# A change to a kernel

A Trainium2 kernel in Tile for eight cores. Each change is traced through the code before it is run; then its result is given, and at the end why.

## The inputs

From the reference program:

~~~python
D_MODEL = 1024
BATCH = 1
SEQ = 256
DEPTH = 2
CHUNK = 64
QBLK = 128
N_ATTN_HEADS = 8
ATTN_HEAD_DIM = 64
N_IDX_HEADS = 8
IDX_HEAD_DIM = 64
TOPK_MAX = 256
N_GLA_HEADS = 4
GLA_HEAD_K = 64
GLA_HEAD_V = 128
GLA_GATE_RANK = 16
GLA_GATE_TAU = 16.0
D_FF = 2816
PLE_DIM = 256
EPS = 1e-6
ATTN_W = N_ATTN_HEADS * ATTN_HEAD_DIM
IDX_Q_W = N_IDX_HEADS * IDX_HEAD_DIM
GLA_K_W = N_GLA_HEADS * GLA_HEAD_K
GLA_V_W = N_GLA_HEADS * GLA_HEAD_V
SPLIT_SIZES = (ATTN_W, ATTN_W, ATTN_W, IDX_Q_W, IDX_HEAD_DIM, N_IDX_HEADS,
               GLA_K_W, GLA_K_W, GLA_V_W, GLA_V_W, GLA_GATE_RANK, D_MODEL, D_MODEL)
W_IN = 5720
kernel_name = "hybrid_dsa_gla_macaron_ple"
_drawn_inputs = setup_float32
def setup_float32(seed: int = 0) -> dict:
    key = jax.random.key(0)
    ks = jax.random.split(key, 24)
    nrm = lambda k, shape, fan: jax.random.normal(k, shape, jnp.float32) * (fan ** -0.5)
    gain = lambda k, shape: 1.0 + 0.01 * jax.random.normal(k, shape, jnp.float32)
    L = DEPTH
    return {
        "x": jax.random.normal(ks[0], (BATCH, SEQ, D_MODEL), jnp.float32),
        "p": jax.random.normal(ks[1], (DEPTH, BATCH, SEQ, PLE_DIM), jnp.float32),
        "w_in": nrm(ks[2], (L, D_MODEL, W_IN), D_MODEL),
        "gla_gate_w2": nrm(ks[3], (L, GLA_GATE_RANK, GLA_K_W), GLA_GATE_RANK),
        "gla_gate_b": 0.1 * jax.random.normal(ks[4], (L, GLA_K_W), jnp.float32),
        "gla_norm": gain(ks[5], (L, GLA_HEAD_V)),
        "w_branch_a": nrm(ks[6], (L, ATTN_W, D_MODEL), ATTN_W),
        "w_branch_b": nrm(ks[7], (L, GLA_V_W, D_MODEL), GLA_V_W),
        "w_out": nrm(ks[8], (L, D_MODEL, D_MODEL), D_MODEL),
        "norm_ff1": gain(ks[9], (L, D_MODEL)),
        "norm_mix": gain(ks[10], (L, D_MODEL)),
        "norm_ff2": gain(ks[11], (L, D_MODEL)),
        "norm_ple": gain(ks[12], (L, D_MODEL)),
        "ff1_w_gate": nrm(ks[13], (L, D_MODEL, D_FF), D_MODEL),
        "ff1_w_up": nrm(ks[14], (L, D_MODEL, D_FF), D_MODEL),
        "ff1_w_down": nrm(ks[15], (L, D_FF, D_MODEL), D_FF),
        "ff2_w_gate": nrm(ks[16], (L, D_MODEL, D_FF), D_MODEL),
        "ff2_w_up": nrm(ks[17], (L, D_MODEL, D_FF), D_MODEL),
        "ff2_w_down": nrm(ks[18], (L, D_FF, D_MODEL), D_FF),
        "ple_w_proj": nrm(ks[19], (L, PLE_DIM, D_MODEL), PLE_DIM),
        "ple_w_gate": nrm(ks[20], (L, D_MODEL, D_MODEL), D_MODEL),
        "norm_final": gain(ks[21], (D_MODEL,)),
    }
def setup_float32(seed=0):
    import zlib
    import numpy as np
    out = dict(_drawn_inputs(seed))
    spreads = {}
    factors = {'gla_gate_b': 3.043,
     'gla_norm': 8.0,
     'norm_ff1': 4.909,
     'norm_mix': 3.511,
     'norm_ff2': 8.0,
     'norm_ple': 8.0,
     'norm_final': 5.49}
    for name, (base, spread) in spreads.items():
        noise = np.random.default_rng([zlib.crc32(name.encode()), seed]).standard_normal(out[name].shape)
        drawn = base * np.exp(spread * noise) if base else spread * noise
        out[name] = __import__('jax').numpy.asarray(drawn.astype(out[name].dtype))
    for name, factor in factors.items():
        out[name] = (out[name] * factor).astype(out[name].dtype)
    return out
def setup_inputs():
    return {k: jnp.asarray(v).astype(jnp.bfloat16) for k, v in setup_float32(0).items()}
~~~

## The kernel

This version passes the check below. Parts that the changes do not touch are left out, as marked.

~~~python
import ml_dtypes
import numpy as np
import concourse.bass as bass
from concourse import mybir
BF = mybir.dt.bfloat16
FP = mybir.dt.float16
F32 = mybir.dt.float32
I32 = mybir.dt.int32
AF = mybir.ActivationFunctionType
OP = mybir.AluOpType
AX = mybir.AxisListType
G = [list(range(8))]
ALL = ("core_a", "core_b", "hbm")
L, S, D, R8, NR = 2, 256, 1024, 8, 32
FT = D // 128
DFF = 352
KT = ((0, 128), (128, 128), (256, 96))
EPS = 1e-6
NEG = -1.0e30
INADM = -2.0e30
O_AQ, O_AK, O_AV, O_IQ, O_IK, O_IW = 0, 512, 1024, 1536, 2048, 2112
O_GQ, O_GK, O_GV, O_GR, O_GA, O_MA, O_MB = 2120, 2376, 2632, 3144, 3656, 3672, 4696
# ... lines 23 to 59 left out
def kernel(tc, ins, outs):
# ... lines 61 to 67 left out
    with tc.sbuf_pool(name="const", bufs=1) as cp, tc.sbuf_pool(name="wts", bufs=2) as wp, \
            tc.sbuf_pool(name="act", bufs=1) as ap, tc.psum_pool(name="ps", bufs=7) as pp, tc.psum_pool(name="wps", bufs=1) as wpp:
        def ps(name):
            return pp.tile([128, 512], F32, name=name, tag="ps")
        def T(shape, dt, name, bufs=None):
            return ap.tile(shape, dt, name=name, tag=name, **({"bufs": bufs} if bufs else {}))
        xrow = cp.tile([32, D], BF, name="xrow")
        xall = wp.tile([128, 2, D], BF, name="xall", tag="pg", bufs=1)
        for i in range(2):
            nc.sync.dma_start(out=xall[:, i, :], in_=ins["x"][0, 128 * i:128 * i + 128, :])
        idb = cp.tile([128, 128], BF, name="idb")
# ... lines 79 to 81 left out
        NV = 4 * L + 1
        grow1 = cp.tile([L * 8, 128], BF, name="grow1")
# ... lines 84 to 87 left out
        def want(key, shape, bufs, parts):
            def alloc():
                if key not in Wt:
                    Wt[key] = wp.tile(shape, BF, name=key[0] + "_t", tag=key[0] if key[0] not in ("g1", "g2") else "g", bufs=bufs)
                return Wt[key]
            for fn in parts:
                queue.append((key, alloc, fn))
        def pump(anchor, n):
            for _ in range(min(n, len(queue))):
                _, alloc, fn = queue.pop(0)
                last[0] = anchor
                t = alloc()
                for d in fn(t):
                    if anchor is not None:
                        tc.add_manual_dep(d.ins, anchor.ins.name, mybir.DependencyInfo(
                            mybir.DependencyClass.Sync, mybir.DependencyReason.DATA), reason="pace")
        last = [None]
        def W(key):
            while any(q[0] == key for q in queue):
                pump(last[0], 1)
            return Wt[key]
        def kp(ap_):
            return ap_.rearrange("(k p) f -> p k f", p=128)
        def ff_gu(l, f):
            def half(nm, off, k0):
                def fn(t):
                    return [nc.sync.dma_start(out=t[:, k0:k0 + 4, off:off + DFF],
                                              in_=kp(ins[f"{f}_w_{nm}"][l, :, :])[:, k0:k0 + 4, :])]
                return fn
            want(("gu", l, f), [128, 8, 2 * DFF], 3,
                 [half("gate", 0, 0), half("gate", 0, 4), half("up", DFF, 0), half("up", DFF, 4)])
        def ff_dn(l, f):
            src = ins[f"{f}_w_down"]
            want(("dn", l, f), [128, 3, D], 2, [
                lambda t: [nc.sync.dma_start(out=t[:, 0, :], in_=src[l, 0:128, :])],
                lambda t: [nc.sync.dma_start(out=t[:, 1, :], in_=src[l, 128:256, :])],
                lambda t: [nc.sync.dma_start(out=t[0:96, 2, :], in_=src[l, 256:352, :])]])
        def mix_idx(l):
            w = ins["w_in"]
            want(("wik", l), [128, 8, 136], 2, [lambda t: [
                nc.sync.dma_start(out=t[:, :, 64:136], in_=kp(w[l, :, O_IK:O_IK + 72]))]])
            want(("wiq", l), [128, 8, 512], 2, [
                (lambda k: lambda t: [nc.sync.dma_start(out=t[:, k:k + 4, :], in_=kp(w[l, :, O_IQ:O_IQ + 512])[:, k:k + 4, :])])(k)
                for k in (0, 4)])
        def mix_own(l):
            w = ins["w_in"]
            def cols(off, n, at, mul=None):
                m = n if mul is None else mul
                def fn(t):
                    return [nc.sync.dma_start(out=t[:, :, at:at + n], in_=kp(w[l, :, bass.ds(off, n)]))]
                return fn
# ... lines 139 to 153 left out
        def mix_out(l):
            want(("wo", l), [128, D], 2, [lambda t: [nc.sync.dma_start(out=t[:], in_=ins["w_out"][l, :, :])]])
        def ple(l):
            want(("pw", l), [128, 2, D], 1, [lambda t: [
                nc.sync.dma_start(out=t[:], in_=kp(ins["ple_w_proj"][l, :, :]))]])
            want(("pg", l), [128, 8, D], 1, [
                (lambda k: lambda t: [nc.sync.dma_start(out=t[:, k, :], in_=ins["ple_w_gate"][l, 128 * k:128 * k + 128, :])])(k)
                for k in range(8)])
# ... lines 162 to 173 left out
        epst = cp.tile([128, 1], F32, name="epst")
        nc.vector.memset(epst[:], EPS)
        one16 = cp.tile([128, 64], FP, name="one16")
        nc.vector.memset(one16[:], 1.0)
        mhalf = cp.tile([128, 2], F32, name="mhalf")
        nc.gpsimd.memset(mhalf[:], -0.5)
        pwarm = wpp.tile([128, 512], F32, name="pwarm")
        onesw = cp.tile([128, 512], BF, name="onesw")
        nc.vector.memset(onesw[:], 1.0 / D)
        onesm = onesw[:, 0:128]
        nrow = cp.tile([32, 128], BF, name="nrow")
        nc.vector.memset(nrow[:], 0.0)
        w2 = cp.tile([33, L, 64], BF, name="w2")
        nc.vector.memset(w2[:], 0.0)
        grow2 = cp.tile([(NV - L) * 8, 128], BF, name="grow2")
# ... lines 189 to 193 left out
        id16 = cp.tile([128, 128], FP, name="id16")
# ... lines 195 to 197 left out
        idf = cp.tile([128, 128], F32, name="idf")
        c16 = cp.tile([128, 640], FP, name="c16")
        csel = cp.tile([128, 48], FP, name="csel")
        adm = cp.tile([32, 256], BF, name="adm")
        gaT = cp.tile([33, S], FP, name="gaT")
        nc.gpsimd.memset(gaT[:], 0.0)
        nc.gpsimd.memset(gaT[32:33, :], 1.0)
        prow = cp.tile([32, L, 256], BF, name="prow")
        idn = cp.tile([32, 32], BF, name="idn")
        gnT = cp.tile([128, 32], F32, name="gnT")
        pT = cp.tile([128, 2 * L, NR], BF, name="pT")
        causal, sel16, bmask = c16[:, 512:640], csel[:, 0:32], csel[:, 32:48]
        def late_loads(anchor):
            pump(anchor, 3)
            dep(nc.sync.dma_start(out=csel[:], in_=dsel[:, :]), anchor)
        def later_loads(anchor):
            dep(nc.sync.dma_start(out=c16[:], in_=d16[:, :]), anchor)
            dep(nc.sync.dma_start(out=adm[:], in_=dadm[bass.ds(pid, 1), :, :].rearrange("o p f -> (o p) f")), anchor)
            dep(nc.sync.dma_start(out=w2[0:16, :, :], in_=ins["gla_gate_w2"][:, :, :].rearrange("l k f -> k l f")), anchor)
            dep(nc.sync.dma_start(out=w2[32:33, :, :], in_=ins["gla_gate_b"][:, :].rearrange("(o l) f -> o l f", o=1)), anchor)
        def last_loads(anchor):
            dep(nc.sync.dma_start(out=prow[:], in_=ins["p"][:, 0, :, :].rearrange("l r f -> r l f")), anchor)
        def dep(d, anchor):
            tc.add_manual_dep(d.ins, anchor.ins.name, mybir.DependencyInfo(
                mybir.DependencyClass.Sync, mybir.DependencyReason.DATA), reason="pace")
        with tc.manual_schedule(engines={mybir.EngineType.PE, mybir.EngineType.Activation, mybir.EngineType.DVE, mybir.EngineType.Pool}):
            for _ in range(4):
                nc.tensor.matmul(pwarm[:], onesm, onesw[:], start=True, stop=True)
            gp1 = pp.tile([128, 1024], BF, name="gp", tag="ps")
            nc.tensor.transpose(gp1[:, 0:L * 8], grow1[:], idb[0:L * 8, 0:L * 8])
            gains = cp.tile([128, NV, 8], F32, name="gains")
            nc.vector.tensor_copy(gains[:, 0:L].rearrange("p a b -> p (a b)"), gp1[:, 0:L * 8])
            xts = []
            for i in range(2):
                for j in range(2):
                    xt = pp.tile([128, 1024], BF, name="xt", tag="ps")
# ... lines 234 to 237 left out
            for j in range(2):
                xp = pp.tile([128, 1024], BF, name="xp", tag="ps")
# ... lines 240 to 242 left out
            def setup_gains():
                gp2 = pp.tile([128, 1024], BF, name="gp", tag="ps")
                n2 = (NV - L) * 8
                nc.tensor.transpose(gp2[:, 0:n2], grow2[:], idb[0:n2, 0:n2])
                nc.tensor.transpose(gp2[:, 128:160], nrow[:], idb[0:32, 0:32])
                nc.vector.tensor_copy(gains[:, L:].rearrange("p a b -> p (a b)"), gp2[:, 0:n2])
                nc.vector.tensor_scalar(gnT[:], gp2[:, 128:160], 0.5, None, OP.mult)
            def setup_rest():
                nc.vector.tensor_scalar(idn[:], idb[0:32, 0:32], NEG, None, OP.mult)
            def setup_p():
                ppp = pp.tile([128, 1024], BF, name="ppp", tag="ps")
                for k in range(2 * L):
                    nc.tensor.transpose(ppp[:, k * NR:(k + 1) * NR], prow[:, k // 2, (k % 2) * 128:(k % 2 + 1) * 128], idb[0:32, 0:32])
                nc.vector.tensor_copy(pT[:].rearrange("p a b -> p (a b)"), ppp[:, 0:2 * L * NR])
            XT = [128, 4, NR]
            PCS = ((0, 4), (4, 2), (6, 2))
            def flat(t):
                return t[:].rearrange("p a b -> p (a b)")
            def warm(n):
                for _ in range(n):
                    nc.tensor.matmul(pwarm[:], onesm, onesw[:], start=True, stop=True)
            cur = {}
            def scales(gi, irs=None):
                g2 = T([128, FT, NR], F32, "g2")
                nc.gpsimd.tensor_tensor(g2[:], gains[:, gi].unsqueeze(2).to_broadcast([128, FT, NR]),
                                        cur["rs"][:].unsqueeze(1).to_broadcast([128, FT, NR]), OP.mult)
                cur["g2"] = g2
                cur["irs"] = irs or inv_scale(cur["rs"])[0]
            def row_scale(xs, fill):
                sqs = [T(XT, BF, f"sq{j}") for j in range(2)]
                for j in range(2):
                    nc.scalar.activation(flat(sqs[j]), xs[j], AF.Square)
                fill()
                ss = ps("ss")
                for j in range(2):
                    for k in range(4):
                        nc.tensor.matmul(ss[:, 0:NR], onesm, sqs[j][:, k, :], start=(j + k == 0), stop=(j * 4 + k == FT - 1))
                return finish_scale(ss)
            def finish_scale(ss, root=False):
                rs = T([128, NR], F32, "rs", 2)
                if root:
# ... lines 284 to 290 left out
                cur["ln"] = nc.scalar.activation(ln[:], ss[:, 0:NR], AF.Ln, bias=epst[:, 0:1])
                nc.scalar.activation(rs[:], ln[:], AF.Exp, scale=-0.5)
                return rs
            def inv_scale(rs):
                irs = T([128, NR], F32, "irs", 2)
                a = nc.vector.reciprocal(irs[:], rs[:])
                return irs, a
            def norm(ys, scale_first=False, fill=None, split=False, root=False):
                xg = [T(XT, FP, f"xg{j}") for j in range(2)]
                sq = [T(XT, BF, f"sq{j}") for j in range(2)]
                def gain(j):
                    y3 = ys[j].rearrange("p (a b) -> p a b", b=NR)
                    for a, b in ((0, 2), (2, 4)) if split and j == 0 else ((0, 4),):
                        nc.vector.tensor_tensor(xg[j][:, a:b], y3[:, a:b], cur["g2"][:, 4 * j + a:4 * j + b], OP.mult)
                def square(j):
                    nc.scalar.activation(flat(sq[j]), ys[j], AF.Square)
                for j in range(2):
                    for fn in ((square, gain) if scale_first else (gain, square)):
                        fn(j)
                ss = ps("ss")
# ... lines 311 to 318 left out
            def factor(rs):
                f = T([128, NR], F32, "f")
                a = nc.vector.tensor_tensor(f[:], rs[:], cur["irs"][:], OP.mult)
                cur["rs"] = rs
                return f, a
            def keep(ys):
                xn = []
                for j in range(2):
                    t = T([128, 128], F32, f"x{j}", 2)
                    nc.vector.tensor_copy(t[:], ys[j])
                    xn.append(t)
                return xn
            class Block:
                def __init__(self, tiles, reduce):
                    self.n = len(PCS) if reduce else 0
                    self.red = [T([128, R8, n * NR], FP, f"red{j}", 2) for j, (_, n) in enumerate(PCS)] if reduce else []
                    self.dst = [t[:] for t in self.red] + tiles
                    self.cm = tc.collective(replica_groups=G, shared_outs=self.dst, sems=len(self.dst))
                    self.cc = self.cm.__enter__()
                def put(self, i, src, **kw):
                    inc = self.cc.remote_dma_broadcast_einops(self.dst[i], src, remote_sem=self.cc.sems[i], **kw)
                    self.cc.wait_inc(self.cc.sems[i], inc, acquire=[self.dst[i]])
                def send(self, i, src):
                    self.put(self.n + i, src, repeat="R p f -> S p R f")
                def scatter(self, j, src):
                    self.put(j, src, rearrange="R p S f -> S p R f")
                def close(self):
                    self.cm.__exit__(None, None, None)
            def ff_bufs():
                st = {"hT": [T([128, R8, n, NR], FP, f"hF{j}", 2) for j, n in enumerate((2, 2, 4))], "fall": T([128, R8, NR], F32, "fall", 2)}
                return st, [t[:].rearrange("p a b c -> p a (b c)") for t in st["hT"]] + [st["fall"][:]]
            def mix_bufs():
                st = {"hT": [T([128, R8, n, NR], FP, f"hF{j}", 2) for j, n in enumerate((2, 2, 4))], "ik": T([128, R8, NR], F32, "ik"),
                      "mall": T([32, R8, 256], BF, "mall"), "oall": [T([128, R8, 128], FP, f"oall{b}") for b in range(2)],
                      "oaall": [T([64, R8, 128], FP, f"oaall{b}") for b in range(2)]}
                h = [t[:].rearrange("p a b c -> p a (b c)") for t in st["hT"]]
                return st, [h[0], st["ik"][:], h[2], st["mall"][:], st["oall"][0][H], st["oaall"][1][:], h[1],
                            st["oall"][1][H], st["oaall"][0][:]]
            def end_bufs():
                ts = [wp.tile([32, R8, 256], BF, name="ofin", tag=t, bufs=n) for t, n in (("pg", 1), ("gu", 3), ("gu", 3), ("gu", 3))]
                return {"out": ts}, [t[:] for t in ts]
            H = slice(64, 128)
            def advance(bufs):
                cur["blk"].close()
                cur["st"], tiles = bufs()
                cur["blk"] = Block(tiles, True)
            def reduce_rows(emit, xs, us, filler=None, nwarm=0):
# ... lines 366 to 378 left out
                for f0, n in PCS:
                    c = slice((f0 % 4) * NR, (f0 % 4 + n) * NR)
                    nc.tensor.matmul(ys[f0 // 4][:, c], idf[:], xs[f0 // 4][:, c], start=(f0 % 4 == 0), stop=False, skip_group_check=True)
                if filler:
                    filler()
                warm(nwarm)
                for j, (f0, n) in enumerate(PCS):
                    c0 = (f0 % 4) * NR
                    for r in range(R8):
                        nc.tensor.matmul(ys[f0 // 4][:, c0:c0 + n * NR], id16[:], dst[j][:, r, :], start=False, stop=(r == R8 - 1),
                                         skip_group_check=True)
                seen = T([128, 16], F32, "wsel")
                for j in range(len(PCS)):
                    nc.gpsimd.tensor_copy(seen[0:32, j:j + 1], dst[j][0:32, 0, 0:1])
                return [y[:, 0:128] for y in ys]
            def evac(dst, pst, f0, nf, scale, eng):
                o = dst[:, :, f0:f0 + nf, :].rearrange("p s k r -> p k s r")
                i = pst[:, 0:nf * 256].rearrange("p (k s r) -> p k s r", k=nf, s=R8)
                for k in range(nf):
                    if eng == "act":
                        a = nc.scalar.activation(o[:, k], i[:, k], AF.Copy, scale=scale)
                    else:
                        a = nc.vector.tensor_scalar(o[:, k], i[:, k], scale, None, OP.mult)
                return a
            GROUPS = (((0, 2, "dve"), (2, 2, "act")), ((0, 1, "dve"), (1, 1, "act")), ((0, 1, "dve"), (1, 1, "act")))
            def partial(j, mm, scale):
                src = T([128, R8, PCS[j][1], NR], FP, f"asrc{j}")
                psts = [ps("pd") for _ in GROUPS[j]]
# ... lines 407 to 411 left out
                for b, kk, ft in pieces:
                    mm(psts[b][:, kk * 256:(kk + 1) * 256], ft, (2,) if j == 0 else (0, 1, 2), kk == 0)
                    f0, nf, eng = GROUPS[j][b]
                    if kk == nf - 1:
                        a = evac(src, psts[b], f0, nf, scale, eng)
                return src, a
            def v3(t, n=256):
                return t[:, 0:n].rearrange("p (a b) -> p a b", b=NR)
            def ffn(l, f, ys, us, us2, gnext, bufs, nwarm, first=False, filler=None):
                gu = W(("gu", l, f))
                pt = {}
                def mms(w_, c, half, ks=None):
                    c0, cn = KT[c]
                    if (w_, c) not in pt:
                        pt[w_, c] = ps("pgu")
                    for k in ks or range(4 * half, 4 * half + 4):
                        nc.tensor.matmul(o3(pt[w_, c])[0:cn], gu[:, k, w_ * DFF + c0:w_ * DFF + c0 + cn], rhs(k),
                                         start=(k == 0), stop=(k == FT - 1))
                if first:
                    hall = wp.tile([128, 2, 4, S], FP, name="hall", tag="pw", bufs=1)
                    hF = [hall[:, j] for j in range(2)]
                    def evac_x(i, j, act):
                        o, x4 = hF[j][:, :, 128 * i:128 * i + 128], xts[2 * i + j][:, 0:512].rearrange("p (a b) -> p a b", a=4)
                        if act:
                            for k in range(4):
                                nc.scalar.activation(o[:, k], x4[:, k], AF.Copy, scale=gains[:, l, 4 * j + k:4 * j + k + 1])
                        else:
                            return nc.vector.tensor_tensor(o, x4, gains[:, l, 4 * j:4 * j + 4].unsqueeze(2).to_broadcast([128, 4, 128]),
                                                           OP.mult)
                    evac_x(0, 0, False)
                    evac_x(0, 1, True)
                    evac_x(1, 0, False)
                    evac_x(1, 1, False)
                    rhs = lambda k: hF[k // 4][:, k % 4, :]
                    o3 = lambda t: t[:, 0:256]
                    def early():
                        mms(0, 0, 0)
                        mms(0, 1, 0)
# ... lines 450 to 453 left out
                    fop = cur["ln"]
                else:
                    xg, rs = norm(ys, split=True)
                    fr, fop = factor(rs)
                blk, fall = cur["blk"], cur["st"]["fall"]
                if first:
                    blk.send(0, fr[:])
                    late_loads(fop)
                else:
                    hT = cur["st"]["hT"]
                    for i, (j, a, b) in enumerate(((0, 0, 2), (0, 2, 4), (1, 0, 4))):
                        blk.send(i, xg[j][:, a:b].rearrange("p a b -> p (a b)"))
                    blk.send(3, fr[:])
                    rhs = lambda k: hT[k // 2][:, :, k % 2, :] if k < 4 else hT[2][:, :, k - 4, :]
                    o3 = v3
                pump(fop, us)
# ... lines 470 to 480 left out
                def gate(c, whole=True):
                    cn = KT[c][1]
                    sg = T([128, S], F32, f"sg{c}")
                    nc.vector.tensor_tensor(sg[0:cn, :], pt[0, c][0:cn, 0:256], fa[0:cn, :], OP.mult)
                    nc.scalar.activation(sg[0:cn, :], sg[0:cn, :], AF.Silu)
                    if whole:
                        nc.vector.tensor_tensor(sg[0:cn, :], sg[0:cn, :], fa[0:cn, :], OP.mult)
                    return sg
                def up(c, sg):
                    cn = KT[c][1]
                    nc.vector.scalar_tensor_tensor(aT[0:cn, c, :], pt[1, c][0:cn, 0:256], 1.0 / 16, sg[0:cn, :], OP.mult, OP.mult)
                if first:
                    mms(0, 2, 0)
                    for c in range(3):
                        mms(0, c, 1)
                    sgs = [gate(c, False) for c in range(3)]
                    for c in range(3):
                        cn = KT[c][1]
# ... lines 499 to 502 left out
                        if c == 0:
                            setup_gains()
                            scales(gnext, irs)
                else:
                    for ks in ((0, 1), (2, 3), (4, 5, 6, 7)):
                        mms(0, 0, 0, ks)
# ... lines 509 to 514 left out
                    for half in range(2):
                        mms(0, 2, half)
                    sg2 = gate(2, False)
                    for half in range(2):
                        mms(1, 1, half)
# ... lines 520 to 524 left out
                    up(2, sg2)
                nc.scalar.preload_act_table_set("natural_log_exp_and_others" if f == "ff1" else "sqrt_and_others")
                dn = W(("dn", l, f))
                if f == "ff1":
                    wik = W(("wik", l))
                    nc.gpsimd.tensor_copy(wik[:, :, 0:64], wik[:, :, 64:128])
                def mm(o, ft, cs, first):
                    for c in cs:
                        cn = KT[c][1]
                        nc.tensor.matmul(o, dn[0:cn, c, ft * 128:(ft + 1) * 128], aT[0:cn, c, :], start=(c == 0 and first),
                                         stop=(c == 2), skip_group_check=True)
# ... lines 536 to 538 left out
            def mixer(l, ys):
# ... lines 540 to 544 left out
                def fill(j, xg):
                    if j == 0:
                        warm(1)
                    else:
                        for k in range(4):
                            nc.tensor.matmul(pik[:, 0:NR], wik[:, k, 0:128], xg[0][:, k, :], start=(k == 0), stop=False)
                xg, rs = norm(ys, scale_first=True, fill=fill)
                h = lambda k: xg[k // 4][:, k % 4, :]
                hTk = lambda k: hT[k // 2][:, :, k % 2, :] if k < 4 else hT[2][:, :, k - 4, :]
                ikl = T([128, NR], F32, "ikl")
                for k in range(4, FT):
                    nc.tensor.matmul(pik[:, 0:NR], wik[:, k, 0:128], h(k), start=False, stop=(k == FT - 1))
                xf = [T(XT, F32, f"xf{j}") for j in range(2)]
                iks = T([128, NR], F32, "f")
                def gained(j):
                    nc.vector.tensor_tensor(xf[j][:], ys[j].rearrange("p (a b) -> p a b", b=NR),
                                            gains[:, L + l, 4 * j:4 * j + 4].unsqueeze(2).to_broadcast(XT), OP.mult)
# ... lines 562 to 573 left out
                scales(2 * L + l)
                pump(iop, 8 if l == 0 else 7)
                if l == 0:
                    last_loads(iop)
# ... lines 578 to 597 left out
                nc.scalar.copy(iq[:], piq[:, 0:128])
                nc.scalar.activation(wab[:], iwv[:, 1:2], AF.Abs)
                nc.scalar.activation(wsg[:], iwv[:, 1:2], AF.Sign)
                nc.vector.tensor_scalar(selw[:], sel16, wsg[:, 0:1], None, OP.mult)
                warm(1)
                hR = T([128, FT, R8, NR], FP, "hR")
                pga, pq0, pq1 = ps("pga"), ps("pq"), ps("pq")
                def proj(pst, c0, n, ks, m0=0):
                    for k in ks:
                        nc.tensor.matmul(v3(pst)[0:n], win[:, k, c0:c0 + n], hTk(k), start=(k == 0), stop=(k == FT - 1))
                pI = ps("pI")
                def score(lhs, rhs, start, stop):
                    for g in range(2):
                        nc.tensor.matmul(pI[32 * g:32 * g + 32, 0:128], lhs, rhs[:, 128 * g:128 * g + 128], start=start, stop=stop,
                                         tile_position=(0, 32 * g), skip_group_check=True)
                score(idb[0:32, 0:32], adm[:], True, False)
                pscs = []
                for j in range(2):
                    psc = ps("psc")
                    nc.tensor.matmul(psc[:, 0:256], iq[64 * j:64 * j + 64, :], ik[64 * j:64 * j + 64].rearrange("p a b -> p (a b)"),
                                     start=True, stop=True)
                    pscs.append(psc)
                rl = T([128, 2, 256], FP, "rl")
                nc.vector.tensor_scalar(rl[:, 0, :], pscs[0][:, 0:256], 0.0, iwv[:, 0:1], OP.max, OP.mult)
                nc.scalar.activation(rl[:, 1, :], pscs[1][:, 0:256], AF.Relu, scale=wab[:, 0:1])
                for i in range(2):
                    nc.vector.tensor_copy(hR[:, 2 * i:2 * i + 2], hT[i][:].rearrange("p a b c -> p b a c"))
                if l == 0:
                    warm(2)
                else:
                    proj(pga, 512, 16, range(4))
                score(sel16, rl[:, 0, :], False, False)
                score(selw[:], rl[:, 1, :], False, True)
                nc.gpsimd.tensor_copy(hR[:, 4:8], hT[2][:].rearrange("p a b c -> p b a c"))
                wk = T([64, 128], F32, "wk")
                srt = T([64, 64], F32, "srt")
                for it in range(8):
                    left = pI[0:64, 0:128] if it == 0 else wk[:]
                    nc.vector.max(srt[:, 8 * it:8 * it + 8], left)
                    if it < 7:
                        nc.vector.match_replace(wk[:], srt[:, 8 * it:8 * it + 8], left, NEG * 3)
                top = T([32, 64], F32, "top")
                sc = T([64, 128], F32, "sc")
                nc.scalar.copy(sc[:], pI[0:64, 0:128])
                thr64 = T([32, 1], F32, "thr64")
                nc.vector.tensor_tensor(top[:], srt[0:32], srt[32:64, ::-1], OP.max)
                nc.vector.tensor_reduce(thr64[:], top[:], AX.X, OP.min)
                msk = T([32, 256], BF, "msk")
                for g in range(2):
                    mop = nc.vector.tensor_tensor(msk[:, 128 * g:128 * g + 128], sc[32 * g:32 * g + 32, :],
                                                  thr64[:].to_broadcast([32, 128]), OP.is_lt)
                proj(pga, 512, 16, range(4 if l > 0 else 0, 8))
                nc.scalar.copy(gaT[0:16, :], pga[0:16, 0:256])
                proj(pq0, 0, 128, range(4))
                pG = ps("pG")
                for b in range(2):
                    nc.tensor.matmul(pG[:, b * 64:(b + 1) * 64], gaT[:, b * 128:(b + 1) * 128], w2[:, l, :], start=True, stop=True)
                proj(pq0, 0, 128, range(4, 8))
                proj(pq1, 128, 128, range(8))
                qT = T([128, S], FP, "qT")
                kT = T([128, S], FP, "kT")
                nls = T([128, 2, 64], FP, "nls")
                ab = T([128, 128], F32, "ab")
                rg = T([128, 128], F32, "rg")
                nc.scalar.activation(ab[:], pG[:, 0:128], AF.Abs)
                nc.scalar.activation(rg[:], pG[:, 0:128], AF.Relu, scale=-1.0)
                nc.scalar.activation(ab[:], ab[:], AF.Exp, scale=-1.0)
                nc.scalar.activation(ab[:], ab[:], AF.Ln, bias=1.0)
                nc.gpsimd.tensor_tensor(flat(nls), rg[:], ab[:], OP.add)
                nc.scalar.activation(qT[:], pq0[:, 0:256], AF.Copy, scale=0.125)
                nc.scalar.copy(kT[:], pq1[:, 0:256])
                prw = ps("prw")
                def rows(b):
                    for k in range(FT):
                        nc.tensor.matmul(prw[:, b * 256:(b + 1) * 256], hR[:, k, 4 * b:4 * b + 4, :].rearrange("p a b -> p (a b)"),
                                         win[:, k, 256:512], start=(k == 0), stop=(k == FT - 1))
                E = T([128, 1024], F32, "E")
                Ew = E[H, 128:896].rearrange("p (b f) -> p b f", b=2)
                En = E[H, :].rearrange("p (b f) -> p b f", b=2)[:, :, 384:512]
                for b in range(2):
                    pE = ps("pE")
                    nc.tensor.matmul(pE[H, 0:384], nls[:, b, :], c16[:, 128 * b:128 * b + 384], start=True, stop=True)
                    nc.scalar.activation(E[H, 512 * b:512 * b + 384], pE[H, 0:384], AF.Exp, scale=-1.0 / 16)
                    nc.scalar.activation(E[H, 512 * b + 384:512 * b + 512], pE[H, 128 - 128 * b:256 - 128 * b], AF.Exp, scale=1.0 / 16)
                nc.scalar.preload_act_table_set("exp_and_others")
                rows(0)
                rows(1)
                pm = ps("pm")
                def gates(j, ks_):
                    for k in ks_:
                        nc.tensor.matmul(v3(pm[:, j * 256:(j + 1) * 256]), wm[:, k, 128 * j:128 * j + 128], hTk(k),
                                         start=(k == 0), stop=(k == FT - 1))
                prv = prw[:].rearrange("p (b f) -> p b f", b=2)
                v = T([128, 2, 192], FP, "v")
                gr = T([128, 2, 64], F32, "gr")
                thr = T([128, 2, 64], F32, "thr")
                q2 = qT[H, :].rearrange("p (b t) -> p b t", b=2)
                k2 = kT[H, :].rearrange("p (b t) -> p b t", b=2)
                qe, ke = T([128, 2, 128], F32, "qe"), T([128, 2, 128], F32, "ke")
                qo, ko = T([128, 2, 64], FP, "qo"), T([128, 2, 64], FP, "ko")
                qs, ks = T([128, 128], FP, "qs"), T([128, 128], FP, "ks")
                nc.gpsimd.tensor_tensor(qe[H], q2, Ew[:, :, 0:128], OP.mult)
                nc.gpsimd.tensor_tensor(ks[H], k2[:, 0, :], E[H, 0:128], OP.mult)
                send(3, msk[:])
                pump(mop, 5 if l == 0 else 4)
                nc.gpsimd.tensor_tensor(qs[H], q2[:, 1, :], E[H, 768:896], OP.mult)
                nc.vector.tensor_tensor(ke[H], k2, En, OP.mult)
                pls = [ps("pl0"), ps("pl1")]
                qblk = ((1, 128, 256), (0, 0, 128))
                ksT, st = T([128, 64], FP, "ksT"), T([128, 128], FP, "st")
                AT = T([128, 2, 128], FP, "AT")
                nmx, sm, rsm, ssq, rst = (T([128, 2], F32, n) for n in ("nmx", "sm", "rsm", "ssq", "rst"))
                P, PT = T([128, 384], FP, "P"), T([128, 384], FP, "PT")
                Dg = T([128, 2, 128], FP, "Dg")
                junk = T([128, 128], F32, "junk")
                sgr, ob = T([128, 2, 64], F32, "sgr"), T([128, 2, 64], FP, "ob")
                osrc, oasrc = [T([128, 128], FP, f"osrc{b}") for b in range(2)], [T([64, 128], FP, f"oasrc{b}") for b in range(2)]
                thg = T([128, 512], F32, "thg")
                wm, wbr, wo = W(("wm", l)), W(("wbr", l)), W(("wo", l))
                for b, o, n in qblk:
                    nc.tensor.matmul(pls[b][:, 0:n], qT[0:64, b * 128:(b + 1) * 128], kT[0:64, 0:n], start=True, stop=False,
                                     skip_group_check=True)
                def mask():
                    for b, o, n in qblk:
                        for r in range(4):
                            nc.tensor.matmul(pls[b][32 * r:32 * r + 32, 0:n], idn[:], mall[:, 4 * b + r, 0:n],
                                             start=False, stop=True, tile_position=(0, 32 * r), skip_group_check=True)
                def row_max():
                    for b, o, n in qblk:
                        nc.vector.tensor_reduce(nmx[:, b:b + 1], pls[b][:, 0:n], AX.X, OP.max, negate=True)
                def expo():
                    for b, o, n in qblk:
                        nc.scalar.activation(P[:, o:o + n], pls[b][:, 0:n], AF.Exp, bias=nmx[:, b:b + 1], accum_out=sm[:, b:b + 1])
                nc.scalar.copy(v[:], prv[:, :, 0:192])
                pks = pp.tile([128, 1024], FP, name="pks", tag="ps")
                nc.tensor.transpose(pks[:, 0:64], ks[H, :], id16[H, 64:128])
                nc.scalar.copy(ksT[:], pks[:, 0:64])
                nc.scalar.copy(gr[:], prv[:, :, 192:256])
                nc.scalar.activation(thr[:], prv[:, :, 192:256], AF.Tanh, scale=0.5)
                nc.vector.tensor_tensor(qo[H], q2[:, :, 64:128], Ew[:, :, 192:256], OP.mult)
                nc.vector.tensor_tensor(ko[H], k2[:, :, 0:64], Ew[:, :, 128:192], OP.mult)
                pA = ps("pA")
                for b in range(2):
                    nc.tensor.matmul(pA[:, b * 128:(b + 1) * 128], ke[H, b, :], qe[H, b, :], start=True, stop=True)
                nc.vector.tensor_tensor(AT[:], pA[:, 0:256].rearrange("p (b t) -> p b t", b=2), causal.unsqueeze(1).to_broadcast([128, 2, 128]), OP.mult)
                pOS = ps("pOS")
                for b in range(2):
                    nc.tensor.matmul(pOS[0:64, b * 64:(b + 1) * 64], ko[H, b, :], qo[H, b, :], start=True, stop=True)
                mask()
                row_max()
                nc.vector.scalar_tensor_tensor(flat(sgr), flat(thr), 1.0, flat(gr), OP.add, OP.mult)
                nc.tensor.matmul(pOS[64:128, 0:128], ksT[:], v[:, 0, 64:192], start=True, stop=True)
                gates(0, range(4))
                nc.scalar.copy(AT[0:64, :, 64:128], pOS[0:64, 0:128].rearrange("p (a b) -> p a b", a=2))
                nc.scalar.copy(st[H], pOS[H, 0:128])
                expo()
                po = ps("po")
                nc.tensor.matmul(po[:, 0:128], AT[:, 0, :], v[:, 0, 64:192], start=True, stop=True)
                nc.tensor.matmul(po[:, 128:256], AT[:, 1, :], v[:, 1, 64:192], start=True, stop=False)
                nc.tensor.matmul(po[:, 128:256], qs[H, :], st[H], start=False, stop=True)
                gates(0, range(4, 6))
                ppt0, ppt1 = ps("ppt0"), ps("ppt1")
                for j in range(2):
                    nc.tensor.matmul(ppt1[:, j * 128:(j + 1) * 128], P[:, (j + 1) * 128:(j + 2) * 128], id16[:], start=True, stop=True)
                nc.tensor.matmul(ppt0[:, 0:128], P[:, 0:128], id16[:], start=True, stop=True)
                pov, prb = ps("pov"), ps("prb")
                rbc = T([64, S], F32, "rbc")
                def inv_sum(b):
                    nc.vector.reciprocal(rsm[:, b:b + 1], sm[:, b:b + 1])
                def diag(b):
                    nc.vector.tensor_scalar(Dg[:, b, :], id16[:], rsm[:, b:b + 1], None, OP.mult)
                def spread(b):
                    c = slice(b * 128, (b + 1) * 128)
                    nc.tensor.matmul(prb[0:64, c], one16[:], Dg[:, b, :], start=True, stop=True)
                    nc.scalar.copy(rbc[:, c], prb[0:64, c])
                def square_sum(b):
                    nc.scalar.activation(junk[:], po[:, b * 128:(b + 1) * 128], AF.Square, scale=128.0 ** -0.5, accum_out=ssq[:, b:b + 1])
                inv_sum(1)
                diag(1)
                inv_sum(0)
                square_sum(0)
                square_sum(1)
                nc.gpsimd.tensor_scalar(ssq[:], ssq[:], EPS, None, OP.add)
                nc.gpsimd.tensor_tensor(rst[:], ssq[:], mhalf[:], OP.pow)
                nc.vector.tensor_copy(PT[:, 128:384], ppt1[:, 0:256])
                diag(0)
                nc.scalar.copy(PT[:, 0:128], ppt0[:, 0:128])
                spread(1)
                gates(0, range(6, 8))
                nc.tensor.matmul(pov[0:64, 128:256], v[:, 0, 0:64], PT[:, 128:256], start=True, stop=False)
                nc.tensor.matmul(pov[0:64, 128:256], v[:, 1, 0:64], PT[:, 256:384], start=False, stop=True)
                spread(0)
                nc.tensor.matmul(pov[0:64, 0:128], v[:, 0, 0:64], PT[:, 0:128], start=True, stop=True)
                for b in (1, 0):
                    c = slice(b * 128, (b + 1) * 128)
                    nc.vector.tensor_tensor(oasrc[b][:], pov[0:64, c], rbc[:, c], OP.mult)
                    send(5 if b else 8, oasrc[b][:])
                for b in range(2):
                    nc.vector.scalar_tensor_tensor(ob[:, b, :], po[:, b * 128:b * 128 + 64], rst[:, b:b + 1], sgr[:, b, :], OP.mult, OP.mult)
                pbts = [pp.tile([128, 1024], FP, name="pbt", tag="ps") for b in range(2)]
                for b in range(2):
                    gates(1, ((0, 1, 2, 3), (4,))[b])
                    nc.tensor.transpose(pbts[b][64:128, 0:128], ob[:, b, :], id16[:])
                    gop = nc.scalar.activation(osrc[b][H, :], pbts[b][H, 0:128], AF.Copy, scale=gnT[H, l:l + 1])
                    send(7 if b else 4, osrc[b][H])
                gates(1, range(5, 8))
                advance(ff_bufs)
                nc.scalar.activation(thg[:], pm[:], AF.Tanh, scale=0.5)
                pump(gop, 3)
                nc.scalar.preload_act_table_set("natural_log_exp_and_others")
                m1 = [T([128, S], FP, f"m1{j}") for j in range(2)]
                warm(1)
                pya, pyb = [ps("pya"), ps("pya")], [ps("pyb"), ps("pyb")]
                for b in (1, 0):
                    for r in range(R8):
                        nc.tensor.matmul(pya[b][:, 0:128], wbr[0:64, r, :], oaall[b][:, r, :], start=(r == 0), stop=(r == R8 - 1))
                for b in (1, 0):
                    c = slice(128 * b, 128 * b + 128)
                    nc.vector.scalar_tensor_tensor(m1[0][:, c], thg[:, c], 1.0, pya[b][:, 0:128], OP.add, OP.mult)
                for b in range(2):
                    for r in range(R8):
                        nc.tensor.matmul(pyb[b][:, 0:128], wbr[H, r, :], oall[b][H, r, :], start=(r == 0), stop=(r == R8 - 1))
                m = T([128, S], FP, "m")
                for b in range(2):
                    c = slice(128 * b, 128 * b + 128)
                    nc.vector.scalar_tensor_tensor(m1[1][:, c], thg[:, 256 + 128 * b:384 + 128 * b], 1.0, pyb[b][:, 0:128], OP.add, OP.mult)
                for b in range(2):
                    c = slice(128 * b, 128 * b + 128)
                    nc.vector.tensor_tensor(m[:, c], m1[0][:, c], m1[1][:, c], OP.add)
                warm(2)
                def mm(o, ft, cs, first):
                    if 2 in cs:
                        nc.tensor.matmul(o, wo[:, ft * 128:(ft + 1) * 128], m[:], start=first, stop=True, skip_group_check=True)
                return reduce_rows(lambda j: partial(j, mm, 0.5), xs, 1, nwarm=3)
            def ple_proj(l):
                pw = W(("pw", l))
                ppe = ps("ppe")
                for ft in range(FT):
                    for k in range(2):
                        nc.tensor.matmul(ppe[:, ft * NR:(ft + 1) * NR], pw[:, k, ft * 128:(ft + 1) * 128], pT[:, 2 * l + k, :],
                                         start=(k == 0), stop=(k == 1))
                pe = T([128, 256], F32, "pe")
                nc.scalar.activation(pe[:], ppe[:, 0:256], AF.Copy, scale=0.5)
                cur["pe"] = pe
            def ple_stage(l, ys):
                pgw = W(("pg", l))
                pe = cur["pe"]
                pgts = [ps("pgt"), ps("pgt")]
                def part(i, hs, js):
                    for j in js:
                        for ft in range(4):
                            for k in range(4):
                                nc.tensor.matmul(pgts[j][:, ft * NR:(ft + 1) * NR],
                                                 pgw[:, 4 * i + k, (4 * j + ft) * 128:(4 * j + ft + 1) * 128],
                                                 hs[i][:, k, :], start=(i + ft + k == 0), stop=(i == 1 and k == 3),
                                                 skip_group_check=True)
                hs, rs = norm(ys, scale_first=True, fill=lambda j, hs: part(0, hs, (0,)) if j else None, root=True)
                part(0, hs, (1,))
                part(1, hs, (0, 1))
                fr, _ = factor(rs)
                if l + 1 < L:
                    scales(l + 1, cur["rms"])
                ths = []
                for j in range(2):
                    pgt = pgts[j]
                    th = T([128, 128], F32, f"th{j}")
                    nc.vector.tensor_tensor(th[:].rearrange("p (a b) -> p a b", b=NR), v3(pgt, 128),
                                            fr[:].unsqueeze(1).to_broadcast(XT), OP.mult)
                    nc.scalar.activation(th[:], th[:], AF.Tanh, scale=0.5)
                    ths.append(th)
                if l + 1 < L:
                    nc.scalar.preload_act_table_set("natural_log_exp_and_others")
                xn = []
                for j in range(2):
                    nc.vector.scalar_tensor_tensor(ths[j][:], ths[j][:], 1.0, pe[:, 128 * j:128 * j + 128], OP.add, OP.mult)
                for j in range(2):
                    t = T([128, 128], F32, f"xn{j}")
                    nc.vector.tensor_tensor(t[:], ys[j], ths[j][:], OP.add)
                    xn.append(t)
                warm(5)
                return xn
            ys = [t[:, 0:128] for t in xps]
            cur["st"] = {"fall": T([128, R8, NR], F32, "fall", 2)}
            cur["blk"] = Block([cur["st"]["fall"][:]], False)
            for l in range(L):
                ys = ffn(l, "ff1", ys, 3 if l == 0 else 8, 3, L + l, mix_bufs, 0 if l == 0 else 2, first=(l == 0), filler=setup_rest if l == 0 else None)
                ys = mixer(l, ys)
                ys = ffn(l, "ff2", ys, 9 + l, 5, 3 * L + l, ff_bufs if l + 1 < L else (lambda: ({}, [])), l, filler=lambda: ple_proj(l))
                ys = [t[:] for t in ple_stage(l, ys)]
            cur["blk"].close()
            cur["st"], tiles = end_bufs()
            cur["blk"] = Block(tiles, False)
            xgs = [T(XT, F32, f"xf{j}") for j in range(2)]
            sqs = [T(XT, BF, f"sq{j}") for j in range(2)]
            for j in range(2):
                nc.scalar.activation(flat(sqs[j]), ys[j], AF.Square)
                nc.vector.tensor_tensor(xgs[j][:], ys[j].rearrange("p (a b) -> p a b", b=NR),
                                        gains[:, 4 * L, 4 * j:4 * j + 4].unsqueeze(2).to_broadcast(XT), OP.mult)
            ss = ps("ss")
            pfs = [ps("pf") for _ in range(4)]
            def rows_of(ks):
                for k in ks:
                    nc.tensor.transpose(pfs[k // 4 * 2 + k % 2][0:32, (k // 2 % 2) * 128:(k // 2 % 2 + 1) * 128], xgs[k // 4][:, k % 4, :], idf[:])
            for j in range(2):
                for k in range(4 * j, 4 * j + 4):
                    nc.tensor.matmul(ss[0:32, 0:1], sqs[j][:, k % 4, :], onesm[:, 0:1], start=(k == 0), stop=(k == FT - 1))
            rows_of(range(FT))
            rr = T([32, 2], F32, "rr")
            nc.vector.tensor_scalar(rr[:, 0:1], ss[0:32, 0:1], EPS, None, OP.add)
            nc.gpsimd.tensor_tensor(rr[:, 1:2], rr[:, 0:1], mhalf[0:32, 0:1], OP.pow)
            for b in range(4):
                orow = T([32, 256], BF, f"orow{b}")
                c = slice(b % 2 * 128, b % 2 * 128 + 128)
                nc.scalar.activation(orow[:, 0:128], pfs[b // 2 * 2][0:32, c], AF.Copy, scale=rr[:, 1:2])
                nc.vector.tensor_scalar(orow[:, 128:256], pfs[b // 2 * 2 + 1][0:32, c], rr[:, 1:2], None, OP.mult)
                cur["blk"].send(b, orow[:])
            cur["blk"].close()
            for b in range(4):
                nc.sync.dma_start(out=out[0].rearrange("(a r) f -> r a f", r=32)[:, :, 256 * b:256 * b + 256], in_=cur["st"]["out"][b][:])
~~~

## The check

Each version is built for the chip and then run in the instruction-level simulator with its race detector on. The run must end, and the outputs must be finite and agree with the reference within bounds. A version can fail by a data race, a semaphore race, a deadlock, NaN or inf, wrong values, a read of memory that it has not written, or a refusal by the build. The simulator fills memory that was never written with NaN and refuses most reads of bytes that still belong to an earlier tile. Tile gives a tile its slot at its first write; tiles of one tag take their slots in the order in which the code first writes them, while other ready work may be reordered; a deadlock over slots is found when the kernel is built. The race detector takes semaphore waits and drains, with what follows from them, as order. Queue order serves between TensorE's matmuls and transposes, except in the row-tile case below; on another engine it does not order a compute instruction's write after an earlier compute instruction's read, whatever the distance. It also counts as data races, when nothing orders them, two engines on one PSUM bank and 32-partition quadrant, reads included; two matmuls from different row tiles of one tiling mode into one bank and quadrant; and two Pool instructions in which different Q7 cores both read or both write the same 16 partitions, the cores being counted from each operand's start partition. A wait on an engine's compute instruction covers its earlier compute instructions. Most reads of SBUF or PSUM bytes last written under another tensor's name are refused, padding included.

## Change 1, to the kernel above

~~~diff
--- before.py
+++ after.py
@@ -725,8 +725,8 @@
                 def row_max():
                     for b, o, n in qblk:
                         nc.vector.tensor_reduce(nmx[:, b:b + 1], pls[b][:, 0:n], AX.X, OP.max, negate=True)
-                def expo():
-                    for b, o, n in qblk:
+                def expo(i):
+                    for b, o, n in qblk[1 - i:2 - i]:
                         nc.scalar.activation(P[:, o:o + n], pls[b][:, 0:n], AF.Exp, bias=nmx[:, b:b + 1], accum_out=sm[:, b:b + 1])
                 nc.scalar.copy(v[:], prv[:, :, 0:192])
                 pks = pp.tile([128, 1024], FP, name="pks", tag="ps")
@@ -736,6 +736,7 @@
                 nc.scalar.activation(thr[:], prv[:, :, 192:256], AF.Tanh, scale=0.5)
                 nc.vector.tensor_tensor(qo[H], q2[:, :, 64:128], Ew[:, :, 192:256], OP.mult)
                 nc.vector.tensor_tensor(ko[H], k2[:, :, 0:64], Ew[:, :, 128:192], OP.mult)
+                gates(0, range(4))
                 pA = ps("pA")
                 for b in range(2):
                     nc.tensor.matmul(pA[:, b * 128:(b + 1) * 128], ke[H, b, :], qe[H, b, :], start=True, stop=True)
@@ -747,20 +748,19 @@
                 row_max()
                 nc.vector.scalar_tensor_tensor(flat(sgr), flat(thr), 1.0, flat(gr), OP.add, OP.mult)
                 nc.tensor.matmul(pOS[64:128, 0:128], ksT[:], v[:, 0, 64:192], start=True, stop=True)
-                gates(0, range(4))
+                gates(0, range(4, 8))
                 nc.scalar.copy(AT[0:64, :, 64:128], pOS[0:64, 0:128].rearrange("p (a b) -> p a b", a=2))
                 nc.scalar.copy(st[H], pOS[H, 0:128])
-                expo()
+                expo(1)
                 po = ps("po")
                 nc.tensor.matmul(po[:, 0:128], AT[:, 0, :], v[:, 0, 64:192], start=True, stop=True)
                 nc.tensor.matmul(po[:, 128:256], AT[:, 1, :], v[:, 1, 64:192], start=True, stop=False)
                 nc.tensor.matmul(po[:, 128:256], qs[H, :], st[H], start=False, stop=True)
-                gates(0, range(4, 6))
                 ppt0, ppt1 = ps("ppt0"), ps("ppt1")
                 for j in range(2):
                     nc.tensor.matmul(ppt1[:, j * 128:(j + 1) * 128], P[:, (j + 1) * 128:(j + 2) * 128], id16[:], start=True, stop=True)
                 nc.tensor.matmul(ppt0[:, 0:128], P[:, 0:128], id16[:], start=True, stop=True)
-                pov, prb = ps("pov"), ps("prb")
+                povs, prb = [ps("pov0"), ps("pov1")], ps("prb")
                 rbc = T([64, S], F32, "rbc")
                 def inv_sum(b):
                     nc.vector.reciprocal(rsm[:, b:b + 1], sm[:, b:b + 1])
@@ -774,33 +774,37 @@
                     nc.scalar.activation(junk[:], po[:, b * 128:(b + 1) * 128], AF.Square, scale=128.0 ** -0.5, accum_out=ssq[:, b:b + 1])
                 inv_sum(1)
                 diag(1)
-                inv_sum(0)
                 square_sum(0)
                 square_sum(1)
+                expo(0)
+                inv_sum(0)
                 nc.gpsimd.tensor_scalar(ssq[:], ssq[:], EPS, None, OP.add)
                 nc.gpsimd.tensor_tensor(rst[:], ssq[:], mhalf[:], OP.pow)
                 nc.vector.tensor_copy(PT[:, 128:384], ppt1[:, 0:256])
                 diag(0)
                 nc.scalar.copy(PT[:, 0:128], ppt0[:, 0:128])
                 spread(1)
-                gates(0, range(6, 8))
-                nc.tensor.matmul(pov[0:64, 128:256], v[:, 0, 0:64], PT[:, 128:256], start=True, stop=False)
-                nc.tensor.matmul(pov[0:64, 128:256], v[:, 1, 0:64], PT[:, 256:384], start=False, stop=True)
+                gates(1, (0,))
+                nc.tensor.matmul(povs[1][0:64, 0:128], v[:, 0, 0:64], PT[:, 128:256], start=True, stop=False)
+                nc.tensor.matmul(povs[1][0:64, 0:128], v[:, 1, 0:64], PT[:, 256:384], start=False, stop=True)
                 spread(0)
-                nc.tensor.matmul(pov[0:64, 0:128], v[:, 0, 0:64], PT[:, 0:128], start=True, stop=True)
+                nc.tensor.matmul(povs[0][0:64, 0:128], v[:, 0, 0:64], PT[:, 0:128], start=True, stop=True)
                 for b in (1, 0):
                     c = slice(b * 128, (b + 1) * 128)
-                    nc.vector.tensor_tensor(oasrc[b][:], pov[0:64, c], rbc[:, c], OP.mult)
+                    nc.vector.tensor_tensor(oasrc[b][:], povs[b][0:64, 0:128], rbc[:, c], OP.mult)
                     send(5 if b else 8, oasrc[b][:])
                 for b in range(2):
                     nc.vector.scalar_tensor_tensor(ob[:, b, :], po[:, b * 128:b * 128 + 64], rst[:, b:b + 1], sgr[:, b, :], OP.mult, OP.mult)
                 pbts = [pp.tile([128, 1024], FP, name="pbt", tag="ps") for b in range(2)]
                 for b in range(2):
-                    gates(1, ((0, 1, 2, 3), (4,))[b])
+                    gates(1, ((1, 2, 3), ())[b])
                     nc.tensor.transpose(pbts[b][64:128, 0:128], ob[:, b, :], id16[:])
-                    gop = nc.scalar.activation(osrc[b][H, :], pbts[b][H, 0:128], AF.Copy, scale=gnT[H, l:l + 1])
+                    if b == 0:
+                        nc.scalar.activation(osrc[b][H, :], pbts[b][H, 0:128], AF.Copy, scale=gnT[H, l:l + 1])
+                    else:
+                        gop = nc.vector.tensor_scalar(osrc[b][H, :], pbts[b][H, 0:128], gnT[H, l:l + 1], None, OP.mult)
                     send(7 if b else 4, osrc[b][H])
-                gates(1, range(5, 8))
+                gates(1, range(4, 8))
                 advance(ff_bufs)
                 nc.scalar.activation(thg[:], pm[:], AF.Tanh, scale=0.5)
                 pump(gop, 3)
~~~

### Trace

1. The hunks in order.
- Hunk 1: `expo` takes an index `i` and loops over `qblk[1 - i:2 - i]`. It touches `P`, `sm`, `nmx`, `pls`.
- Hunk 2: `gates(0, range(4))` now comes before `pA`, so `pm` (tag `ps`, 7 slots) is first written earlier.
- Hunk 3: the second gate call becomes `range(4, 8)`, `expo()` becomes `expo(1)`, `gates(0, range(4, 6))` is removed, and `pov` becomes `povs`, two tiles.
- Hunk 4: `expo(0)` and `inv_sum(0)` come after both `square_sum` calls; `gates(1, (0,))` replaces `gates(0, range(6, 8))`; the `pov` matmuls and reads go to `povs[b]` at columns 0:128; gate group 1 is regrouped; the evacuation of `pbts[1]` moves from ScalarE to VectorE, and `gop` is now that instruction.

2. The slice in `expo`, by hand. `qblk = ((1, 128, 256), (0, 0, 128))`. For `i = 1` the slice is `qblk[0:1]`, so b = 1, o = 128, n = 256: it writes `P[:, 128:384]` and `sm[:, 1:2]`. For `i = 0` the slice is `qblk[1:2]`, so b = 0, o = 0, n = 128: it writes `P[:, 0:128]` and `sm[:, 0:1]`. The argument names the block b, and the two calls together cover all 384 columns.

3. Does each reader of `sm` and `nmx` follow its writer? `inv_sum(1)` reads `sm[:, 1:2]`, after `expo(1)`. `inv_sum(0)` reads `sm[:, 0:1]` and stands directly below `expo(0)`. `diag(0)` reads `rsm[:, 0:1]` later still. `nmx` is filled for both blocks by `row_max()` before either call. These reads are in order.

4. Does each reader of `P` follow its writer? The readers are the three transposing matmuls.
- `ppt1`, j = 0: `P[:, 128:256]`, written by `expo(1)`.
- `ppt1`, j = 1: `P[:, 256:384]`, written by `expo(1)`.
- `nc.tensor.matmul(ppt0[:, 0:128], P[:, 0:128], id16[:], start=True, stop=True)`: columns 0 to 127, which only `expo(0)` writes.

The text order in the new version is `expo(1)`, the `po` matmuls, the `ppt1` matmuls, the `ppt0` matmul, the `povs` and `prb` allocation, the helper definitions, `inv_sum(1)`, `diag(1)`, `square_sum(0)`, `square_sum(1)`, and only then `expo(0)`. The `ppt0` matmul is an unchanged context line of hunk 3 and is executed where it stands, not wrapped in a function. It is therefore issued before the write of its operand.

5. Could dependency tracking turn this around? Tile records read-after-write from the order in which the code is traced. At the `ppt0` matmul the only write to this `P` is the one to columns 128:384. The later `expo(0)` then becomes a write after that read, so the tracked edge makes `expo(0)` wait for the matmul. The region is also under `tc.manual_schedule` for PE and Activation, so each of the two issues its own instructions in the written order. The read comes first on every schedule.

6. What do the bytes hold at l = 0? `P` comes from `T([128, 384], FP, "P")`, tag `P`, bufs 1, in pool `act`, and no printed line writes columns 0:128 before this point. They are unwritten, on all 128 partitions. The simulator fills them with NaN, and the read is one of memory never written. At l = 1 the same columns hold layer 0's tile `P`, so a fresh value is not available there either.

7. Is anything met earlier, at build, over PSUM slots? Live `ps` tiles at each first write, counted in text order: `prw` with `pls[1]` and `pls[0]` makes 3; `pks` makes 4, ending at the `ksT` copy; `prw` ends at the `thr` activation, before the new `gates(0, range(4))`; so `pm` makes 3, `pA` 4, and `pOS` 4 after `pA` is consumed by `AT`. After the `st` copy and `expo(1)`, `pls[0]` and `pm` remain; `po` makes 3, `ppt1` 4, `ppt0` 5. `expo(0)` frees `pls[0]`, and the two `PT` copies free `ppt1` and `ppt0`. Then come `prb` 3, `povs[1]` 4, and `povs[0]` 4 after `prb` is read by the `rbc` copy of `spread(0)`. After the `ob` reads of `po`, `pm` and the two `pbt` tiles make at most 3. Seven slots hold that with room to spare, so the extra `povs` tile and the earlier `pm` form no cycle.

8. Are the gate sums in `pm` still whole? Group 0 takes k = 0..3, then 4..7. Group 1 takes (0), (1, 2, 3), (), and range(4, 8), so k runs 0..7 once with `start` at 0 and `stop` at 7. The page "PSUM — Partial Sum Buffer" of the Trainium skill states that a starting matmul clears the written-bits of the whole bank but leaves the data. Group 1's start now comes after group 0's k = 7, so group 0 has nothing left to accumulate. `thg` reads both afterwards. `wm` is fetched by `W(("wm", l))` ahead of the first gate call.

9. `povs`: block 1 writes columns 0:128 with a start and an accumulation; block 0 has one matmul in its own bank. The reads use `povs[b][0:64, 0:128]` with `rbc[:, c]`, shape 64 × 128 on both sides. The old second start in the same bank is gone, and the indices agree.

10. The new VectorE evacuation: `pbts[1][H, 0:128]` fp16 from PSUM, scalar `gnT[H, l:l + 1]` float32, output fp16 in SBUF, all on partitions 64 to 127. The Trainium skill's "PSUM — Partial Sum Buffer" lets VectorE read any dtype there at element alignment, and the one tensor input from PSUM is within its limit. ScalarE reads `pbts[0]`, a different bank. `gop` is assigned at b = 1 before `pump(gop, 3)`. All operands are legal.

11. The ScalarE `square_sum` reads and VectorE `ob` reads of `po` are on one bank, but Tile orders two engines on one bank of a tensor; the change only inserts `expo(0)` after the squares.

12. Weighing. The lines left out do not bear on `P`. Slots, gate groups, `povs` and the moved evacuation hold. The one fault is certain on every schedule: the `ppt0` matmul of layer 0 reads `P[:, 0:128]` before `expo(0)` writes it. If that read were let through, NaN would travel by `PT` into `povs[0]` and `oasrc[0]`, but the read of unwritten bytes is met first. The forecast is a failure by a read of memory never written.

Verdict before the run: it reads memory that it has not written, or goes out of bounds (chance of passing: 3 in 100).

### Result

The version read memory that it had not written, or went out of bounds.

~~~text
concourse.bass_interp.WorkerFailure: Worker process crashed during simulation: 1 (exit code 1), 2 (exit code 1), 3 (exit code 1), 4 (exit code 1), 5 (exit code 1), 6 (exit code 1), 7 (exit code 1), 8 (exit code 1)
Worker 1 raised RuntimeError: Attempt to read data for sbuf tensor P_729 (id: 120) accessed memory that's uninitialized
(The other workers' errors are in this exception's `raised`, and on stderr.)
~~~

## Trying a fix

Step 4 found this fault: `P_729` in the message is the tile `P`, whose columns 0:128 the `ppt0` matmul reads before `expo(0)` writes them. That matmul must follow `expo(0)` and precede the `PT[:, 0:128]` copy; placing it directly below keeps the split.

~~~diff
--- before.py
+++ after.py
@@ -760,5 +760,4 @@
                 for j in range(2):
                     nc.tensor.matmul(ppt1[:, j * 128:(j + 1) * 128], P[:, (j + 1) * 128:(j + 2) * 128], id16[:], start=True, stop=True)
-                nc.tensor.matmul(ppt0[:, 0:128], P[:, 0:128], id16[:], start=True, stop=True)
                 povs, prb = [ps("pov0"), ps("pov1")], ps("prb")
                 rbc = T([64, S], F32, "rbc")
@@ -778,4 +777,5 @@
                 square_sum(1)
                 expo(0)
+                nc.tensor.matmul(ppt0[:, 0:128], P[:, 0:128], id16[:], start=True, stop=True)
                 inv_sum(0)
                 nc.gpsimd.tensor_scalar(ssq[:], ssq[:], EPS, None, OP.add)
~~~

Every column of `P` is now written before its reader, and `ppt0` before its copy. No other `ps` tile is first written between the old and new places, so the slot order stays `ppt1`, `ppt0`, `prb`. TensorE waits for `expo(0)`, which needs only earlier `po` and `pls[0]` work, so no cycle forms. The remaining risk is a second fault in the moved gates or the VectorE evacuation, hidden until now; it looks small. Chance of passing: 90 in 100.

The patched version passed the check.

The run confirms that this order cures the fault in the simulator; the patched version was not run on a chip. The split `expo`, the earlier gates, `povs` and the VectorE evacuation all stay, and no hunk was tested alone. The patch gives up the chance that the `ppt0` matmul runs ahead of the squares, which the late `expo(0)` rules out anyway. Moving `expo(0)` above that matmul would also mend it.

## Why change 1 failed

The deciding rule is that most reads of SBUF bytes never written are refused, this matmul's operand among them; it comes from the stated check and the message. Before the change one `expo()` call filled the columns of both blocks above every reader, and that alone protected these lines. A chip would be harmed too, by the code's own dataflow: layer 0 would transpose leftover bytes, and layer 1 would transpose layer 0's block-0 probabilities, since `P` has one buffer. Not run.

The trace in hindsight. The forecast was right. Steps 4, 5 and 6 decided it and hold. The patched version keeps every hunk of the change, with the `ppt0` matmul moved, so its pass bears out steps 8 to 10 for the simulator. For step 7 there is evidence from both versions: the failing one was built and reached the simulation, past the point where a deadlock over slots is found, and the patched one ran to its end. That the refusal comes ahead of any NaN, as step 12 said, is confirmed.

To carry over. When a change splits one producer call into per-block calls and moves one of them down, list every reader of each block's columns, including readers on unchanged lines between the old and the new place, and check that each still follows its writer in the traced order.
